# A change to a kernel

A Trainium2 kernel in raw Bass. Each change is traced through the code before it is run; then its result is given, and at the end why.

## The inputs

From the reference program:

~~~python
D_MODEL = 1024
BATCH = 1
SEQ = 128
DEPTH = 2
DEC_BATCH = 1
DEC_SEQ = 512
PAST_LEN = 256
GRID_W = 64
MIX_WIDTH = D_MODEL
ATT_WIDTH = MIX_WIDTH // 2
CONV_WIDTH = MIX_WIDTH - ATT_WIDTH
N_ATT_HEADS = 4
V_HEAD_DIM = ATT_WIDTH // N_ATT_HEADS
QK_HEAD_DIM = V_HEAD_DIM // 2
N_CONV_GROUPS = 8
CONV_K = 3
ROPE_BASE = 10000.0
D_FF = 2816
N_EXPERTS = 8
TOP_K = 2
D_FF_EXPERT = 1408
N_DENSE = (DEPTH + 1) // 2
N_MOE = DEPTH // 2
N_MOD = 6
Q_BLOCK = 128
NORM_EPS = 1e-6
IN_COLS = 3 * ATT_WIDTH + 3 * CONV_WIDTH
kernel_name = 'hybrid_diffattn_shortconv_prefix_dit_step'
_drawn_inputs = setup_inputs
def setup_inputs(seed: int = 0) -> dict:
    key = jax.random.key(seed)
    ks = jax.random.split(key, 21)
    f32 = jnp.float32
    def nrm(k, shape, s):
        return jax.random.normal(k, shape, f32) * s
    return {
        'x_prompt': nrm(ks[0], (BATCH, SEQ, D_MODEL), 1.0),
        'x_sample': nrm(ks[1], (DEC_BATCH, DEC_SEQ, D_MODEL), 1.0),
        'cache_k': nrm(ks[2], (DEC_BATCH, DEPTH, PAST_LEN, N_ATT_HEADS, 2, QK_HEAD_DIM), 1.0),
        'cache_v': nrm(ks[3], (DEC_BATCH, DEPTH, PAST_LEN, N_ATT_HEADS, V_HEAD_DIM), 1.0),
        'c': nrm(ks[4], (DEC_BATCH, D_MODEL), 1.0),
        'c_ctx': nrm(ks[5], (D_MODEL,), 1.0),
        'w_ada': nrm(ks[6], (DEPTH, D_MODEL, N_MOD * D_MODEL), 0.5 * D_MODEL ** -0.5),
        'b_ada': nrm(ks[7], (DEPTH, N_MOD * D_MODEL), 0.01),
        'norm_mix_g': 1.0 + nrm(ks[8], (DEPTH, D_MODEL), 0.02),
        'norm_ffn_g': 1.0 + nrm(ks[9], (DEPTH, D_MODEL), 0.02),
        'w_in': nrm(ks[10], (DEPTH, D_MODEL, IN_COLS), D_MODEL ** -0.5),
        'lambda_qk': nrm(ks[11], (DEPTH, 4, QK_HEAD_DIM), 0.1),
        'subln_g': 1.0 + nrm(ks[12], (DEPTH, V_HEAD_DIM), 0.02),
        'conv_w': nrm(ks[13], (DEPTH, CONV_K, CONV_WIDTH), CONV_K ** -0.5),
        'w_out': nrm(ks[14], (DEPTH, MIX_WIDTH, D_MODEL), MIX_WIDTH ** -0.5),
        'w_gu_dense': nrm(ks[15], (N_DENSE, D_MODEL, 2 * D_FF), D_MODEL ** -0.5),
        'w_down_dense': nrm(ks[16], (N_DENSE, D_FF, D_MODEL), D_FF ** -0.5),
        'w_router': nrm(ks[17], (N_MOE, D_MODEL, N_EXPERTS), D_MODEL ** -0.5),
        'w_gu_moe': nrm(ks[18], (N_MOE, N_EXPERTS, D_MODEL, 2 * D_FF_EXPERT), D_MODEL ** -0.5),
        'w_down_moe': nrm(ks[19], (N_MOE, N_EXPERTS, D_FF_EXPERT, D_MODEL), D_FF_EXPERT ** -0.5),
        'final_g': 1.0 + nrm(ks[20], (D_MODEL,), 0.02),
    }
def setup_inputs(seed=0):
    import zlib
    import numpy as np
    out = dict(_drawn_inputs(seed))
    spreads = {}
    factors = {'norm_mix_g': 2.804,
     'norm_ffn_g': 3.576,
     'subln_g': 24.885,
     'final_g': 8.812,
     'cache_k': 8.0,
     'cache_v': 8.0}
    for name, (base, spread) in spreads.items():
        noise = np.random.default_rng([zlib.crc32(name.encode()), seed]).standard_normal(out[name].shape)
        drawn = base * np.exp(spread * noise) if base else spread * noise
        out[name] = __import__('jax').numpy.asarray(drawn.astype(out[name].dtype))
    for name, factor in factors.items():
        out[name] = (out[name] * factor).astype(out[name].dtype)
    return out
~~~

## The kernel

This version passes the check below. Parts that the changes do not touch are left out, as marked.

~~~python
from contextlib import ExitStack
import concourse.bass as bass
from concourse import mybir
P = 128
D = 1024
KB = D // P
CTX, LAT, PAST = 128, 512, 256
T = CTX + LAT
HALF = T // 2
TT = T // P
NKEY = LAT + PAST
KCOLS = T + PAST
KT = KCOLS // P
LAYERS = 2
HEADS, QK, VH = 4, 64, 128
CONV_BLOCKS = 4
EXPERTS = 8
CAP = 208
ROUNDS = -(-T // CAP)
ST = -(-CAP // P)
ROWS = [min(P, CAP - P * _i) for _i in range(ST)]
FF = 1408
FB = FF // P
EPS = 1e-6
CHUNK = 8 * P
RAW, SPLIT = 6, 3
ADA_CH, IN_CH, OUT_CH, UNIT_CH = 48, 24, 8, 33
LAM_INIT = [0.8 - 0.6 * 2.718281828459045 ** (-0.3 * l) for l in range(LAYERS)]
SWAP = [(i + 16) % 32 for i in range(32)]
# ... lines 30 to 33 left out
ALU = mybir.AluOpType
ACT = mybir.ActivationFunctionType
AX = mybir.AxisListType.X
SEGMENTS = [(0, slice(0, CTX), slice(0, CTX), 0), (0, slice(CTX, HALF), slice(CTX, HALF), 1),
            (1, slice(0, HALF), slice(HALF, T), 1)]
TOKENS_OF = [(slice(0, CTX), 0), (slice(CTX, T), 1)]
def unit_groups():
    groups = []
    for c in range(2 * FB):
        groups.append((c, c, True, True, [(i, i) for i in range(KB)]))
    pieces = [(d, k) for d in range(KB) for k in range(FB)]
    for c in range(FB):
        part = [(i, *pieces[8 * c + i]) for i in range(8)]
        for d in sorted({p[1] for p in part}):
            mine = [(i, k) for i, dd, k in part if dd == d]
            groups.append((2 * FB + c, 2 * FB + d, mine[0][0] == 0, mine[-1][1] == FB - 1, mine))
    return groups
UNIT = unit_groups()
EXPERT = [("gather", i, i, None) for i in range(2)] + [("turn", i, 2 + i, None) for i in range(ST)] \
    + [("scatter", d, 4 + d, None) for d in range(KB)] + [("gu", c, 12 + c, c) for c in range(2 * FB)] \
    + [("down", k, 34, 2 * FB + k) for k in range(FB)]
EXPERT_BLOCKS = 36
EXPERT_OPERANDS = 2 + FB + ST
MORE = (ROUNDS - 1) * EXPERTS
LAST_E = EXPERTS - 1
FAR = 65536.0
def main_items():
    out = [("idx", 0, 0), ("tr", 0, 0), ("tr", 0, 1)]
    for e in range(EXPERTS):
        for c in range(2 * FB):
# ... lines 64 to 66 left out
            if e == LAST_E and c in (5, 6):
                out.append(("turn", e, c - 5))
            if e == LAST_E and 7 <= c < 7 + TT:
                out.append(("comb", e, c - 7))
# ... lines 71 to 76 left out
def main_plan():
    rows, q, g, n = [], 0, 0, 0
    for kind, e, i in main_items():
        if kind == "comb":
            rows.append((kind, e, i, None, None, None))
            continue
        c = n if kind in ("gu", "down") else None
        rows.append((kind, e, i, q, g if kind != "down" else g - (2 if i else 0), c))
        q += 1
        g += (2 if i == 0 else 0) if kind == "down" else 1
        n += c is not None
    return rows, q, g, n
MAIN, MAIN_Q, MAIN_G, MAIN_N = main_plan()
LO_BASE = [0]
for _e in range(EXPERTS):
    LO_BASE.append(LO_BASE[-1] + 2 + FB + (ST if _e == LAST_E else 0))
ADA_FIRST = [("rows", 0, 0), ("rows", 0, 1), ("turn", 0, 0), ("norm", 0, 0), ("rows", 1, 0), ("spread", 0, 0),
             ("rows", 1, 1), ("turn", 1, 0)]
ADA_BLOCK = {("rows", 0): 0, ("rows", 1): 1, ("turn", 0): 2, ("turn", 1): 3, ("norm", 0): 4, ("spread", 0): 4}
QUAD = 4
def mingle(items, groups, allowed):
    ada = [("rows", g, q) for g in groups for q in range(2)]
    spots = [i for i in range(len(items)) if allowed(i)]
    at = {}
    for n, row in enumerate(ada):
        i = n * len(spots) // len(ada)
        at.setdefault(spots[i], []).append(("ada",) + row)
        if row[2] == 1:
            at.setdefault(spots[min(i + 1, len(spots) - 1)], []).append(("ada", "turn", row[1], 0))
    out = []
    for i, item in enumerate(items):
        out.append(item)
        out += at.get(i, [])
    return out
DENSE = mingle([("unit", u, i) for u in range(2) for i in range(len(UNIT))], range(5, 9),
               lambda i: i > 1 and i % len(UNIT) < 2 * FB)
IN_KINDS = [("k", j) for j in range(4)] + [("q", j) for j in range(4)] + [("v", j) for j in range(4)] \
    + [("gc", j) for j in range(4)] + [("xin", j) for j in range(4)] + [("gb", j) for j in range(4)]
IN_SEQ = {l: [] for l in range(LAYERS)}
for _c, (_kind, _j) in enumerate(IN_KINDS):
    for _l in range(LAYERS):
        IN_SEQ[_l].append((_kind, _j))
        if _kind == "gc":
            IN_SEQ[_l].append(("turn", _j))
IN_SEQ[0] = mingle(IN_SEQ[0], range(2, 5), lambda i: i > 0)
IN_SEQ[1] = mingle(IN_SEQ[1], range(9, 12), lambda i: i > 0)
def numbered(seq):
    out, c = [], 0
    for item in seq:
        has = item[0] == "unit" and UNIT[item[2]][2] or item[0] not in ("turn", "unit", "ada")
        out.append((item, c if has else None))
        c += has
    return out, c
def blocks_of(seq):
    at, count, out = {}, 0, []
    for item in seq:
        key = item if item[0] == "ada" else (item[1], UNIT[item[2]][1])
        if key not in at:
            at[key] = count
            count += 1
        out.append(at[key])
    return out, count
IN_ITEMS = {l: numbered(IN_SEQ[l]) for l in range(LAYERS)}
DENSE_ITEMS = numbered(DENSE)
DENSE_BLOCKS = blocks_of(DENSE)
PAD = {}
def plan():
    at, n, q, g = {}, 0, 0, 0
    for l in range(LAYERS):
        items, chunks = IN_ITEMS[l]
        steps = [("ada", 0, len(ADA_FIRST), 5)] if l == 0 else []
        steps += [("norm1", 0, 2 * l, l), ("in", chunks, len(items), len(items)),
                 ("sub", 0, HEADS, None), ("out", OUT_CH, OUT_CH, OUT_CH), ("norm2", 0, 2, 1)]
# ... lines 150 to 164 left out
AT = plan()
NORM_AT = [(0, ADA_FIRST.index(("norm", 0, 0)), ADA_BLOCK["norm", 0]), AT[0, "norm2"], AT[1, "norm1"],
           AT[1, "norm2"], AT["final"]]
SPREAD_AT = [ADA_FIRST.index(("spread", 0, 0))] + [_at[1] + 1 for _at in NORM_AT[1:]]
ROWS_AT = [AT[0, "ada"][1] + ADA_FIRST.index(("rows", 0, 0))] + [
    AT[_l, _stage][1] + _i for _l, _stage, _seq in ((0, "in", IN_SEQ[0]), (0, "ffn", DENSE), (1, "in", IN_SEQ[1]))
    for _i, _item in enumerate(_seq) if _item[:2] == ("ada", "rows")]
ROWS_FIRST = [AT[0, "ada"][1] + ADA_FIRST.index(("rows", _g, _q)) for _g in range(2) for _q in range(2)]
STEPS = [(h, t, 0, CTX) if t == 0 else (h, t, CTX, NKEY) for h in range(HEADS) for t in range(TT)]
NS = len(STEPS)
def tails(i):
    return sum(nk > 512 for _, _, _, nk in STEPS[:i + 1])
TAILS = tails(NS - 1)
def hybrid_step(nc, xT, condT, ada_w, in_w, out_w, gu_w, down_w, router_w, b_ada, g_mix, g_ffn, g_fin, lam_qk,
                subln, conv_w, kcT, vc, cos, sin, ident, iota, below, moe_down_w, y, newk, newv):
    with ExitStack() as ctx:
        def sb(name, shape, dt=F32, c=ctx):
            return c.enter_context(nc.sbuf_tensor(name, shape, dt))
        def sem(name):
            return ctx.enter_context(nc.semaphore(name))
# ... lines 185 to 202 left out
        ones = sb("ones", [P, P])
# ... lines 204 to 206 left out
        fold = sb("fold", [P, 2])
# ... lines 208 to 259 left out
            ada_raw = sb("ada_raw", [P, QUAD, D], c=mix)
        att = ada_raw[:].rearrange("p a b -> p (a b)")[:, 0:HEADS * T].rearrange("p (h t) -> p h t", h=HEADS)
        lq = pr[:].rearrange("p a b c -> p (a b c)")[:, HEADS * T:].rearrange("p (l c) -> p l c", l=LAYERS)
        mrow = pT[:].rearrange("p a b -> p (a b)")[:, 0:D]
# ... lines 264 to 284 left out
            before = sb("before", [P, TT + 1, EXPERTS], c=moe)
# ... lines 286 to 293 left out
        ps = ctx.enter_context(nc.psum_tensor("ps", [P, 4, 2, 512], F32))
        S = ps[:, 0:3].rearrange("p a b c -> p a (b c)")
        PT = ps[:, 3].rearrange("p b c -> p (b c)")[:, 0:NKEY]
        OT = ps[:, 3, 1, NKEY - 512:512].rearrange("p (a b) -> p a b", a=2)
# ... lines 298 to 300 left out
        mm_done = sem("mm_done")
# ... lines 302 to 308 left out
        ones_set = sem("ones_set")
# ... lines 310 to 312 left out
        ada_full = sem("ada_full")
# ... lines 314 to 323 left out
        xn_done = sem("xn_done")
# ... lines 325 to 394 left out
        h_rows = nc.dram_tensor("h_rows", (T, D), F32, kind="Internal").ap()
        y_rows = nc.dram_tensor("y_rows", (LAST_E * CAP, D), F32, kind="Internal").ap()
        block = ctx.enter_context(nc.Block())
        count = 0
        operand = {}
        for l in range(LAYERS):
            for what, k in (("h1", KB), ("cat", KB), ("h2", KB), ("act", 2 * FB if l % 2 == 0 else 0)):
                if l % 2 and what == "h2":
                    k = 0
                operand[l, what] = count
                count += k
        @block.sync
        def _(sp):
            def load(n, src, it=0, per=0):
                if n >= RAW:
                    sp.wait_ge(lo_done, n - RAW + 1 + per * it)
                sp.dma_start(raw[:, n % RAW, :], src).then_inc(raw_full[n % RAW], 16)
            def load_cache(l):
                sp.dma_start(kT[:, :, T:KCOLS], kcT[l]).then_inc(cache_in[l], 16)
                sp.dma_start(vtok[:, TT:KT, :], vc[l]).then_inc(cache_in[l], 16)
            def quad(l, grp, q):
                return ada_w[l, KB * grp + QUAD * q:KB * grp + QUAD * (q + 1)].rearrange("c p d -> p c d")
            def load_rows(u, l, grp, q):
                sp.wait_ge(mm_done, ROWS_AT[u - 1] + 1)
                sp.dma_start(ada_raw[:], quad(l, grp, q)).then_inc(ada_full, 16)
            sp.dma_start(cond[:], condT).then_inc(cond_in, 16)
            sp.dma_start(ada_raw[:], quad(0, 0, 0)).then_inc(ada_full, 16)
            for dst, src in ((bada, b_ada), (idn, ident), (gmix, g_mix)):
                sp.dma_start(dst[:], src).then_inc(consts_in, 16)
            for kb in range(KB):
                sp.dma_start(x[:, kb, :], xT[:, kb, :]).then_inc(x_in[kb], 16)
            sp.dma_start(ada_pro[:, 0], quad(0, 0, 1)).then_inc(pro_full[0], 16)
            sp.dma_start(ada_pro[:, 1], quad(0, 1, 0)).then_inc(pro_full[1], 16)
            for hf in range(2):
                cols = slice(512 * hf, 512 * (hf + 1))
                sp.dma_start(ada_pro[:, 2, :, cols], quad(0, 1, 1)[:, :, cols]).then_inc(pro_full[2 + hf], 16)
            n, u = 0, 1
            late = [(gffn, g_ffn), (gfin, g_fin), (subg, subln), (convw, conv_w), (cos_s, cos), (sin_s, sin),
                    (wr, router_w), (iot, iota), (bel, below)]
            for l in range(LAYERS):
                w = 0
                for item, c in IN_ITEMS[l][0]:
                    if c == 2 and l == 0:
                        for dst, src in late:
                            sp.dma_start(dst[:], src).then_inc(late_in, 16)
                    if c == RAW:
# ... lines 441 to 446 left out
                        load_cache(l)
                    if item[:2] == ("ada", "rows"):
                        load_rows(u, item[2] // 6, item[2] % 6, item[3])
                        u += 1
# ... lines 451 to 460 left out
                if l % 2 == 0:
                    sp.wait_ge(alo_done, operand[l, "cat"] + KB)
                    for item, c in DENSE_ITEMS[0]:
                        if item[:2] == ("ada", "rows"):
                            load_rows(u, item[2] // 6, item[2] % 6, item[3])
                            u += 1
# ... lines 467 to 471 left out
                    def experts(first):
                        with sp.Fori(0, EXPERTS // 2) as it:
                            for c in range(2, 2 * UNIT_CH + 2):
                                u, cc = c // UNIT_CH, c % UNIT_CH
                                e = 2 * it + u
                                src = gu_w[2 * FB * (2 + e) + cc] if cc < 2 * FB else moe_down_w[e, cc - 2 * FB]
                                load(n + c, src, first + it, 2 * UNIT_CH)
# ... lines 479 to 499 left out
            sp.wait_ge(v_out, 16 * LAYERS)
        @block.tensor
        def _(pe):
            def open_block(g, it=0, per=0):
                if g >= 4:
                    pe.wait_ge(blk_free, g - 3 + per * it)
            def product(out, wsl, opnd_hi, opnd_lo, first, last):
                s, i = wsl
                whi = w_hi[:, s, i * P:(i + 1) * P]
                wlo = w_lo[:, s, i * P:(i + 1) * P]
                for w, o, f, e in ((whi, opnd_hi, first, False), (whi, opnd_lo, False, False),
                                   (wlo, opnd_hi, False, last)):
                    for hf in range(2):
                        ins = nc.tensor.matmul(out[:, hf, 0:HALF], w, o[:, hf * HALF:(hf + 1) * HALF],
                                               start=f, stop=e)
                return ins
            def project_out(l, opnd):
                n0, q0, g0 = AT[l, "out"]
                order = [4, 5, 6, 7, 0, 1, 2, 3]
                for c in range(2, OUT_CH):
                    pe.wait_ge(lo_done, n0 + c + 1)
                    open_block(g0 + c)
                    for j, k in enumerate(order):
                        ins = product(ps[:, (g0 + c) % 4], ((n0 + c) % SPLIT, k), a_hi[:, k, :], a_lo[:, k, :],
                                      j == 0, j == KB - 1)
                    ins.then_inc(mm_done, 1)
            def sums_of(g, col, parts):
                for t in range(TT):
                    for squares in parts:
                        ins = nc.tensor.matmul(ps[:, g % 4, 0, col + t:col + t + 1], squares[:, t * P:(t + 1) * P],
                                               ones[:, 0:1], start=squares is parts[0], stop=squares is parts[-1])
                ins.then_inc(mm_done, 1)
            def spread(g, d):
                for hf in range(2):
                    ins = nc.tensor.matmul(ps[:, g % 4, hf, 0:HALF], ones[:], d[:, hf * HALF:(hf + 1) * HALF],
                                           start=True, stop=True)
                ins.then_inc(mm_done, 1)
            def norm_sums(i):
                n0, q0, g0 = NORM_AT[i]
                open_block(g0)
                pe.wait_ge(ss_add, KB * (i + 1))
                sums_of(g0, 0, [ss[:], sq[:, (KB - 1) % 2, :]])
            def norm_spread(i):
                pe.wait_ge(diag_ready, i + 1)
                spread(NORM_AT[i][2], diag[:].rearrange("p t c -> p (t c)"))
            def weigh_conditions(src, g, q, first, last, arrived=()):
                for hf in range(2):
                    if arrived:
                        pe.wait_ge(arrived[hf], 16)
                    for j in range(QUAD):
                        ins = nc.tensor.matmul(ps[32 * j:32 * (j + 1), g % 4, hf, :], cs[:, QUAD * q + j, :],
                                               src[:, j, hf * 512:(hf + 1) * 512], start=first, stop=last)
                    if arrived and hf == 0:
                        ins.then_inc(half_rows, 1)
                ins.then_inc(mm_done, 1)
            def turn_rows(g, count, halves=False):
                pe.wait_ge(row_done, count)
                open_block(g)
                for j in range(KB):
                    if halves and j == KB // 2:
                        pe.wait_ge(row_done, count + 1)
                    ins = nc.tensor.matmul(ps[:, g % 4, 0, 2 * j:2 * j + 2], mrow[:, j * P:(j + 1) * P], fold[:],
                                           start=True, stop=True)
                ins.then_inc(mm_done, 1)
            def two_blocks(blocks, opnd, order, j0=0, j1=KB):
                if j0 == 0:
                    for n, g in blocks:
                        pe.wait_ge(lo_done, n + 1)
                        open_block(g)
                for j in range(j0, j1):
                    k = order[j]
                    pe.wait_ge(alo_done, opnd + j + 1)
                    for n, g in blocks:
                        ins = product(ps[:, g % 4], (n % SPLIT, k), a_hi[:, k, :], a_lo[:, k, :], j == 0, j == KB - 1)
                        if j == KB - 1:
                            ins.then_inc(mm_done, 1)
            pe.wait_ge(ones_set, 1)
            for l in range(LAYERS):
                if l == 0:
                    n0, q0, g0 = AT[l, "ada"]
                    pe.wait_ge(cs_ready, 1)
                    for kind, grp, q in ADA_FIRST:
                        g = g0 + ADA_BLOCK[kind, grp]
                        if (kind, grp, q) == ("rows", 0, 0):
                            pe.wait_ge(ada_full, 16)
                            weigh_conditions(ada_raw, g, q, True, False)
                        elif (kind, grp, q) == ("rows", 1, 1):
                            weigh_conditions(ada_pro[:, 2], g, q, False, True, pro_full[2:])
                        elif kind == "rows":
                            pe.wait_ge(pro_full[2 * grp + q - 1], 16)
                            weigh_conditions(ada_pro[:, 2 * grp + q - 1], g, q, q == 0, q == 1)
                        elif kind == "norm":
                            norm_sums(0)
                        elif kind == "spread":
                            norm_spread(0)
                        else:
                            pe.wait_ge(fold_ready, 1)
                            turn_rows(g, grp + 1, grp == 1)
                    u = 1
                else:
# ... lines 600 to 603 left out
                for b, (item, c) in enumerate(IN_ITEMS[l][0]):
                    if b < 2:
                        continue
                    kind, j = item[0], item[1]
                    if kind == "ada":
                        if item[1] == "turn":
                            turn_rows(g0 + b, item[2] + 2)
                        else:
                            open_block(g0 + b)
                            pe.wait_ge(ada_full, 16 * (u + 1))
                            weigh_conditions(ada_raw, g0 + b, item[3], True, True)
                            u += 1
                        continue
                    if kind != "turn":
                        pe.wait_ge(lo_done, n0 + c + 1)
                    open_block(g0 + b)
                    if kind == "turn":
                        pe.wait_ge(vt_ready, 4 * l + j + 1)
                        for t in range(TT):
                            ins = nc.tensor.transpose(ps[:, (g0 + b) % 4, t // 4, (t % 4) * P:(t % 4 + 1) * P],
                                                      vT[:, j, t * P:(t + 1) * P], idn[:])
                    else:
# ... lines 626 to 651 left out
                def weigh_values(i):
                    h, t, k0, nk = STEPS[i]
                    pe.wait_ge(pt_ready, l * NS + i + 1)
                    for j in range(nk // P):
                        ins = nc.tensor.matmul(OT[:, i % 2, :], pT[:, i % 2, j * P:(j + 1) * P],
                                               vtok[:, k0 // P + j, h * VH:(h + 1) * VH],
                                               start=(j == 0), stop=(j == nk // P - 1))
                    ins.then_inc(pv_done, 1)
                def turn_weights(i, j0, j1, done):
                    for j in range(j0, j1):
                        ins = nc.tensor.transpose(PT[:, j * P:(j + 1) * P], pr[:, i % 2, 0, j * P:(j + 1) * P], idn[:])
                    ins.then_inc(done, 1)
                on0, oq0, og0 = AT[l, "out"]
                order = [4, 5, 6, 7, 0, 1, 2, 3]
                def first_chunks(cs_, j0, j1):
                    for j in range(j0, j1):
                        k = order[j]
                        pe.wait_ge(alo_done, operand[l, "cat"] + j + 1)
                        for c in cs_:
                            ins = product(ps[:, (og0 + c) % 4], ((on0 + c) % SPLIT, k), a_hi[:, k, :], a_lo[:, k, :],
                                          j == 0, j == KB - 1)
                            if j == KB - 1:
                                ins.then_inc(mm_done, 1)
# ... lines 675 to 714 left out
                if l % 2 == 0:
                    two_blocks([(n0, g0), (n0 + 1, g0 + 1)], operand[l, "h2"], list(range(KB)))
                    for i, (item, c) in enumerate(DENSE_ITEMS[0]):
# ... lines 718 to 720 left out
                        if item[0] == "ada":
                            if item[1] == "turn":
                                turn_rows(g, item[2] + 2)
                            else:
                                open_block(g)
                                pe.wait_ge(ada_full, 16 * (u + 1))
                                weigh_conditions(ada_raw, g, item[3], True, True)
                                u += 1
# ... lines 729 to 773 left out
                    def scatter(g, d, u, j=0, per=None):
                        for st_ in range(ST):
                            rows = slice(0, ROWS[st_])
                            for part in (ey_hi, ey_lo):
                                for hf in range(2):
                                    ins = nc.tensor.matmul(ps[:, g % 4, hf, 0:HALF], part[rows, st_, d * P:(d + 1) * P],
                                                           selT[rows, u, st_, hf * HALF:(hf + 1) * HALF],
                                                           start=(st_ == 0 and part is ey_hi),
                                                           stop=(st_ == ST - 1 and part is ey_lo))
                        ins.then_inc(mm_done, 1)
                    def up_chunk(n, out, sums):
                        for k in range(KB):
                            whi = w_hi[:, n % SPLIT, k * P:(k + 1) * P]
                            wlo = w_lo[:, n % SPLIT, k * P:(k + 1) * P]
                            both = hg[:, k].rearrange("p a c -> p (a c)")
                            if k < KB - 1:
                                nc.tensor.matmul(sums, whi, both, start=(k == 0), stop=False)
                                nc.tensor.matmul(out, wlo, hg[:, k, 0, :], start=False, stop=False)
                            else:
                                nc.tensor.matmul(out, wlo, hg[:, k, 0, :], start=False, stop=False)
                                ins = nc.tensor.matmul(sums, whi, both, start=False, stop=True)
                        return ins
                    def down_chunk(n, g, k):
                        for st_ in range(ST):
                            for a, w in ((ea_hi, w_hi), (ea_lo, w_hi), (ea_hi, w_lo)):
                                for hf in range(2):
                                    ins = nc.tensor.matmul(
                                        ps[0:ROWS[st_], (g + st_) % 4, hf, :],
                                        a[:, k, st_ * P:st_ * P + ROWS[st_]],
                                        w[:, n % SPLIT, hf * 512:(hf + 1) * 512],
                                        start=(k == 0 and a is ea_hi and w is w_hi),
                                        stop=(k == FB - 1 and w is w_lo))
                        return ins
                    def turn_slots(slot, i, e):
                        slots = slice(i * P, i * P + ROWS[i])
                        for t in range(TT):
                            nc.tensor.transpose(ps[0:ROWS[i], slot, t // 4, (t % 4) * P:(t % 4 + 1) * P],
                                                sel[:, t, slots].bitcast(F32), idn[:])
                        for t in range(TT):
                            ins = nc.tensor.matmul(ps[0:ROWS[i], slot, 1, 256:258], sel[:, t, slots],
                                                   grouped[:, t, e, :], start=(t == 0), stop=(t == TT - 1))
                        return ins
# ... lines 816 to 903 left out
                    def experts(first):
                        with pe.Fori(0, EXPERTS // 2) as it:
                            for u in range(2):
                                expert(u, it, first + it)
# ... lines 908 to 924 left out
        def _(act):
            def split_hi(n, q, it=0, pern=0, perq=0):
                s = n % SPLIT
                act.wait_ge(raw_full[n % RAW], 16 * (n // RAW + 1) + 16 * (pern // RAW) * it)
                if q > 0:
                    act.wait_ge(mm_done, q + perq * it)
                nc.scalar.activation(w_hi[:, s, :], raw[:, n % RAW, :], ACT.Copy).then_inc(hi_done, 1)
            def square(i, kb, dst_sem=sq_done):
                m = KB * i + kb
                if i == 0:
                    act.wait_ge(x_in[kb], 16)
                else:
                    act.wait_ge(x_new, KB * (i - 1) + kb + 1)
                if m >= 2:
                    act.wait_ge(ss_add, m - 1)
                nc.scalar.activation(sq[:, m % 2, :], x[:, kb, :], ACT.Square).then_inc(dst_sem, 1)
            def root(i, width):
                n0, q0, g0 = NORM_AT[i]
                act.wait_ge(mm_done, q0 + 1)
                nc.scalar.activation(rms[:, 0, :], ps[:, g0 % 4, 0, 0:TT], ACT.Sqrt,
                                     bias=eps[:, 0:1], scale=1.0 / width).then_inc(root_done, 1)
            def modulate(i, opnd):
                l, which = i // 2, i % 2
                act.wait_ge(mod_ready, 2 * l + which + 1)
                for kb in range(KB):
# ... lines 950 to 961 left out
                    nc.scalar.activation(a_hi[:, kb, :], tt[:, kb % 2, :], ACT.Copy).then_inc(ahi_done, 1)
            def take_rows(grp, g0):
                nc.scalar.activation(mrow.rearrange("p (a b) -> p a b", a=2),
                                     ps[:, (g0 + ADA_BLOCK["rows", grp]) % 4, :, :], ACT.Copy).then_inc(row_done, 1)
            def take_half_rows(grp, g0, hf):
                nc.scalar.activation(mrow[:, 512 * hf:512 * (hf + 1)],
                                     ps[:, (g0 + ADA_BLOCK["rows", grp]) % 4, hf, :], ACT.Copy).then_inc(row_done, 1)
            act.wait_ge(cond_in, 16)
            act.wait_ge(cs_clear, 1)
            nc.scalar.activation(cs[:, :, 0:2], cond[:], ACT.Silu).then_inc(cs_ready, 1)
            for l in range(LAYERS):
                if l == 0:
                    n0, q0, g0 = AT[l, "ada"]
                    act.wait_ge(ones_set, 3)
                    for kb in range(KB):
                        square(0, kb)
                    act.wait_ge(mm_done, ROWS_FIRST[1] + 1)
                    take_rows(0, g0)
                    root(0, D)
                    act.wait_ge(mm_done, q0 + ADA_FIRST.index(("turn", 0, 0)) + 1)
                    act.wait_ge(half_rows, 1)
                    take_half_rows(1, g0, 0)
                    act.wait_ge(mm_done, ROWS_FIRST[3] + 1)
                    take_half_rows(1, g0, 1)
                    split_hi(0, 0)
                    split_hi(1, 0)
                else:
                    root(2 * l, D)
                modulate(2 * l, operand[l, "h1"])
                n0, q0, g0 = AT[l, "in"]
                for b, (item, c) in enumerate(IN_ITEMS[l][0]):
# ... lines 993 to 1013 left out
                def exponentials(m):
                    i, s = m // 2, m % 2
                    nk = STEPS[i][3]
                    act.wait_ge(max_done, 2 * l * NS + m + 1)
                    if i >= 2:
                        act.wait_ge(tr_done, l * NS + i - 1)
                    nc.scalar.activation(pr[:, i % 2, s, 0:nk], S[:, m % 3, 0:nk], ACT.Exp,
                                         bias=nbias[:, m % 4:m % 4 + 1],
                                         accum_out=rsum[:, STEPS[i][0], STEPS[i][1], s:s + 1])\
                        .then_inc(exp_done, 1)
                def take_tail(i):
                    nk = STEPS[i][3]
                    if i >= 2:
                        act.wait_ge(pv_done, l * NS + i - 1)
                    if nk > 512:
                        act.wait_ge(tr_tail, TAILS * l + tails(i))
                        nc.scalar.activation(pT[:, i % 2, 512:nk], PT[:, 512:nk], ACT.Copy).then_inc(pt_tail, 1)
                def take_transposed(i):
                    nk = STEPS[i][3]
                    act.wait_ge(tr_done, l * NS + i + 1)
                    nc.scalar.activation(pT[:, i % 2, 0:min(nk, 512)], PT[:, 0:min(nk, 512)], ACT.Copy)\
                        .then_inc(pt_ready, 1)
                def square_head(h):
                    act.wait_ge(att_ready, l * NS + (h + 1) * TT)
                    if h >= 2:
                        act.wait_ge(att_sum, HEADS * l + h - 1)
                    nc.scalar.activation(sq[:, h % 2, :], att[:, h, :], ACT.Square).then_inc(att_sq, 1)
# ... lines 1041 to 1109 left out
                    def slots_of(slot, u, i):
                        rows = slice(0, ROWS[i])
                        nc.scalar.activation(selT[rows, u, i, 0:512], ps[rows, slot, 0, :], ACT.Copy)
                        nc.scalar.activation(selT[rows, u, i, 512:T], ps[rows, slot, 1, 0:T - 512], ACT.Copy)
                        nc.scalar.activation(gsl[rows, u, i, :], ps[rows, slot, 1, 256:258], ACT.Copy)\
                            .then_inc(selT_ready, 1)
                    def gathered(slot, i):
                        nc.scalar.activation(
                            hg[:, 4 * i:4 * i + 4, 0, :].rearrange("p (a k) c -> p a k c", a=2),
                            ps[:, slot, :, 0:2 * CAP].rearrange("p a (k c) -> p a k c", k=2), ACT.Copy)\
                            .then_inc(ahi_done, 1)
                    def outputs_hi(g, u):
                        for st_ in range(ST):
                            rows = slice(0, ROWS[st_])
                            nc.scalar.activation(ey_hi[rows, st_, :].rearrange("p (a b) -> p a b", a=2),
                                                 ps[rows, (g + st_) % 4], ACT.Copy,
                                                 scale=gslot[rows, u, st_:st_ + 1]).then_inc(ahi_done, 1)
# ... lines 1127 to 1214 left out
                    def experts(first):
                        with act.Fori(0, EXPERTS // 2) as it:
                            for u in range(2):
                                expert(u, it, first + it)
# ... lines 1219 to 1230 left out
        def _(pool):
            nc.gpsimd.memset(ones[:], 1.0).then_inc(ones_set, 1)
            nc.gpsimd.memset(eps[:], EPS).then_inc(ones_set, 1)
            nc.gpsimd.memset(gsl[:], 0.0).then_inc(ones_set, 1)
            def fetch_rows(e):
                pool.wait_ge(slots_ready, e + 1)
                for st_ in range(ST):
                    nc.gpsimd.indirect_dma_start(
                        gx[0:ROWS[st_], st_, :], None, h_rows,
                        bass.IndirectOffsetOnAxis(ap=slot_row[0:ROWS[st_], st_:st_ + 1], axis=0),
                        bounds_check=T - 1, oob_is_err=False).then_inc(gx_in, 16)
            def put_rows(e):
                pool.wait_ge(ey_ready, ST * (e + 1))
                for st_ in range(ST):
                    r0 = e * CAP + st_ * P
                    nc.gpsimd.dma_start(y_rows[r0:r0 + ROWS[st_], :], ey[0:ROWS[st_], st_, :]).then_inc(yg_out, 16)
            def fetch_outputs(places, experts, done):
                for t in range(TT):
                    for o in range(2):
                        if 2 * t + o == 5:
                            pool.wait_ge(done, 16 * (2 * t + o))
                        nc.gpsimd.indirect_dma_start(
                            yab[:, o, t, :], None, y_rows[0:experts * CAP, :],
                            bass.IndirectOffsetOnAxis(ap=places[:, o, t:t + 1], axis=0),
                            bounds_check=experts * CAP - 1, oob_is_err=False).then_inc(done, 16)
# ... lines 1256 to 1287 left out
        def _(dve):
            chain = [0]
            def link(ins):
                chain[0] += 1
                ins.then_inc(dve_step, 1)
                dve.wait_ge(dve_step, chain[0])
            def split_lo(n, it=0, pern=0):
                s = n % SPLIT
                dve.wait_ge(hi_done, n + 1 + pern * it)
                nc.vector.tensor_tensor(w_lo[:, s, :], raw[:, n % RAW, :], w_hi[:, s, :].bitcast(F32), ALU.subtract)\
                    .then_inc(lo_done, 1)
            def lo_part(dst, full, hi, done):
                dve.wait_ge(ahi_done, done)
                nc.vector.tensor_tensor(dst, full, hi.bitcast(F32), ALU.subtract).then_inc(alo_done, 1)
            def reciprocal_root(i):
                dve.wait_ge(root_done, i + 1)
                link(nc.vector.reciprocal(rms[:, 0, :], rms[:, 0, :]))
                diagonal(diag[:], 0).then_inc(diag_ready, 1)
            def diagonal(dst, h):
                return nc.vector.tensor_tensor(dst, idn[:].unsqueeze(1).broadcast_to([P, TT, P]),
                                               rms[:, h, :].unsqueeze(2).broadcast_to([P, TT, P]), ALU.mult)
            def halves(a):
                return a.rearrange("p (a b) -> p a b", a=2)
            def norm(i, opnd, between=None):
                if i:
                    reciprocal_root(i)
                g = NORM_AT[i][2]
                dve.wait_ge(mm_done, SPREAD_AT[i] + 1)
                for kb in range(KB):
                    if kb >= 2:
                        dve.wait_ge(h_done, KB * i + kb - 1)
                    nc.vector.tensor_tensor(halves(st[:, kb % 2, :]), halves(x[:, kb, :]), ps[:, g % 4, :, 0:HALF],
                                            ALU.mult).then_inc(xn_done, 1)
                    if kb == 1 and between:
                        between()
                    if kb == KB - 1:
                        dve.wait_ge(xn_done, KB * (i + 1))
                        dve.sem_inc(blk_free, 1)
                    if kb and i != 3:
                        lo_part(a_lo[:, kb - 1, :], tt[:, (kb - 1) % 2, :], a_hi[:, kb - 1, :], opnd + kb)
                if i != 3:
                    lo_part(a_lo[:, KB - 1, :], tt[:, (KB - 1) % 2, :], a_hi[:, KB - 1, :], opnd + KB)
            def residual(l, g, gate, d, x_sem=None):
                for n, (hf, cols, toks, c) in enumerate(SEGMENTS):
                    ins = nc.vector.scalar_tensor_tensor(x[:, d, toks], ps[:, g % 4, hf, cols],
                                                         mods[:, l, gate * KB + d, c:c + 1], x[:, d, toks],
                                                         op0=ALU.mult, op1=ALU.add)
                ins.then_inc(blk_free, 1)
                if x_sem is not None:
                    dve.wait_ge(blk_free, g + 1)
                    dve.sem_inc(x_sem, 1)
            def modulation(l, grp, g, q):
                dve.wait_ge(mm_done, q + 1)
                mine = mods[:, l, grp * KB:(grp + 1) * KB, :]
                col = ps[:, g % 4, 0, 0:2 * KB].rearrange("p (c j) -> p c j", j=2)
                link(nc.vector.tensor_tensor(
                    mine, col,
                    bada[:, l, grp * KB:(grp + 1) * KB].unsqueeze(2).broadcast_to([P, KB, 2]), ALU.add))
                dve.sem_inc(blk_free, 1)
                if grp % 3 == 1:
                    w = grp // 3
                    nc.vector.scalar_tensor_tensor(gains[:, l, w], mine, 1.0,
                                                   (gmix, gffn)[w][:, l, :].unsqueeze(2).broadcast_to([P, KB, 2]),
                                                   op0=ALU.add, op1=ALU.mult).then_inc(mod_ready, 1)
            def modulation_item(item, g, q):
                _, kind, grp, q_ = item
                if kind == "turn":
                    modulation(grp // 6, grp % 6, g, q)
                    return
                dve.wait_ge(mm_done, q + 1)
                rows = mrow.rearrange("p (a b) -> p a b", a=2)
                if q_ == 0:
                    link(nc.vector.tensor_copy(rows, ps[:, g % 4]))
# ... lines 1361 to 1365 left out
            def lambda_sums(l):
                link(nc.vector.tensor_tensor(lp[:, 0:QK], lq[:, l, 0:QK], lq[:, l, QK:2 * QK], ALU.mult))
                link(nc.vector.tensor_tensor(lp[:, QK:], lq[:, l, 2 * QK:3 * QK], lq[:, l, 3 * QK:], ALU.mult))
                nc.vector.tensor_reduce(lsum[:, l, :], lp[:].rearrange("p (a b) -> p a b", a=2), AX, ALU.add)\
                    .then_inc(lam_sum, 1)
                link(nc.vector.tensor_scalar(subgs[:, l:l + 1], subg[:, l:l + 1], 1.0 - LAM_INIT[l], None,
                                             ALU.mult))
            def token_numbers():
                link(nc.vector.tensor_tensor(lp[:], iot[:, 0:P], idn[:], ALU.mult))
                link(nc.vector.tensor_reduce(pcol[:], lp[:], AX, ALU.add))
                nc.vector.tensor_scalar(tokf[:], iot[:, 0:TT], float(P), pcol[:, 0:1], ALU.mult, ALU.add)\
                    .then_inc(tok_set, 1)
            nc.vector.memset(cs[:], 0.0).then_inc(cs_clear, 1)
            dve.wait_ge(consts_in, 16 * 3)
            link(nc.vector.tensor_tensor(fold[:], idn[:, 0:2], idn[:, 32:34], ALU.add))
            link(nc.vector.tensor_tensor(fold[:], fold[:], idn[:, 64:66], ALU.add))
            nc.vector.tensor_tensor(fold[:], fold[:], idn[:, 96:98], ALU.add).then_inc(fold_ready, 1)
            for l in range(LAYERS):
                if l == 0:
                    n0, q0, g0 = AT[l, "ada"]
                    dve.wait_ge(row_done, 1)
                    dve.sem_inc(blk_free, 1)
                    modulation(l, 0, g0 + ADA_BLOCK["turn", 0], q0 + ADA_FIRST.index(("turn", 0, 0)))
                    reciprocal_root(0)
                    def first_gains():
                        dve.wait_ge(row_done, 3)
                        dve.sem_inc(blk_free, 1)
                        split_lo(0)
                        modulation(0, 1, AT[0, "ada"][2] + ADA_BLOCK["turn", 1],
                                   AT[0, "ada"][1] + ADA_FIRST.index(("turn", 1, 0)))
                        split_lo(1)
                norm(2 * l, operand[l, "h1"], first_gains if l == 0 else None)
                n0, q0, g0 = AT[l, "in"]
                lat = slice(CTX, T)
                swp, cv = tt[:, 1, 0:LAT], tt[:, 0, :]
                for b, (item, c) in enumerate(IN_ITEMS[l][0]):
                    kind, j = item[0], item[1]
                    if kind == "ada":
                        modulation_item(item, g0 + b, q0 + b)
                        continue
                    if kind == "turn":
                        dve.wait_ge(mm_done, q0 + b + 1)
                        for t0, t1, bank in ((0, 4, 0), (4, TT, 1)):
                            ins = nc.vector.tensor_copy(vtok[:, t0:t1, j * VH:(j + 1) * VH],
                                                        ps[:, (g0 + b) % 4, bank, 0:(t1 - t0) * P]
                                                        .rearrange("p (t e) -> p t e", e=VH))
                        link(ins)
# ... lines 1413 to 1462 left out
                def row_max(m):
                    if m >= 2 * NS:
                        return
                    dve.wait_ge(scores_done if m % 2 else scores_even, l * NS + m // 2 + 1)
                    nc.vector.tensor_reduce(nbias[:, m % 4:m % 4 + 1], S[:, m % 3, 0:STEPS[m // 2][3]], AX, ALU.max,
                                            negate=True).then_inc(max_done, 1)
                def take_output(i):
                    h, t, _, _ = STEPS[i]
                    dve.wait_ge(pv_done, l * NS + i + 1)
                    nc.vector.tensor_copy(att[:, h, t * P:(t + 1) * P], OT[:, i % 2, :]).then_inc(att_ready, 1)
                def sum_head(h):
                    dve.wait_ge(att_sq, HEADS * l + h + 1)
                    nc.vector.tensor_reduce(ssq[:, h, :], sq[:, h % 2, :].rearrange("p (t c) -> p t c", c=VH), AX, ALU.add)\
                        .then_inc(att_sum, 1)
# ... lines 1477 to 1506 left out
                def scale_head(h):
                    each = att[:, h, :].rearrange("p (t c) -> p t c", c=VH)
                    nc.vector.tensor_tensor(each, each, rms[:, h, :].unsqueeze(2).broadcast_to([P, TT, VH]), ALU.mult)\
                        .then_inc(att_norm, 1)
# ... lines 1511 to 1561 left out
                else:
                    rn, rq, rg = AT[l, "route"]
                    def token_rows(b):
                        dve.wait_ge(ht_done, (0 if b == 1 else b - 2) + 1)
                        dve.sem_inc(blk_free, 1)
# ... lines 1567 to 1614 left out
                    nc.vector.tensor_copy(most_i[:], most[:]).then_inc(most_ready, 1)
                    def selection(e, count):
                        nc.vector.tensor_copy(rcol[:], rank[:, :, e]).then_inc(rcol_set, 1)
                        dve.wait_ge(rcol_set, count + 1)
                        for t in range(TT):
                            ins = nc.vector.tensor_scalar(sel[:, t, :], iot[:], rcol[:, t:t + 1], None, ALU.is_equal)
                        ins.then_inc(sel_ready, 1)
                    def gathered_lo(slot, i, done):
                        dve.wait_ge(ahi_done, done)
                        four = slice(4 * i, 4 * i + 4)
                        nc.vector.tensor_tensor(
                            hg[:, four, 1, :].rearrange("p (a k) c -> p a k c", a=2),
                            ps[:, slot, :, 0:2 * CAP].rearrange("p a (k c) -> p a k c", k=2),
                            hg[:, four, 0, :].bitcast(F32).rearrange("p (a k) c -> p a k c", a=2),
                            ALU.subtract).then_inc(alo_done, 1)
                        dve.wait_ge(alo_done, done)
                        dve.sem_inc(blk_free, 1)
                    def slot_gates(u):
                        nc.vector.tensor_tensor(gslot[:, u, :], gsl[:, u, :, 0], gsl[:, u, :, 1], ALU.add)\
                            .then_inc(gslot_ready, 1)
# ... lines 1635 to 1787 left out
                    def experts(first):
                        with dve.Fori(0, EXPERTS // 2) as it:
                            for u in range(2):
                                expert(u, it, first + it)
# ... lines 1792 to 1822 left out
def kernel(**inputs):
# ... lines 1824 to 1826 left out
    def arr(a):
        return np.ascontiguousarray(a)
    def cols(w):
        *lead, k, n = w.shape
        w = w.reshape(*lead, k // P, P, n // P, P)
        r = len(lead)
        return arr(w.transpose(*range(r), r + 2, r + 1, r, r + 3)).reshape(*lead, n // P, P, k)
    I = {k: np.asarray(v) for k, v in inputs.items()}
# ... lines 1835 to 1838 left out
    ada = arr(I["w_ada"].reshape(LAYERS, KB, P, 6, D).transpose(0, 3, 1, 2, 4)).reshape(LAYERS, ADA_CH, P, D)
# ... lines 1840 to 1853 left out
    def feat(a):
        a = a.reshape(*a.shape[:-1], -1, P)
        return arr(np.moveaxis(a, -1, 0))
# ... lines 1857 to 1859 left out
    row, col = (pos // 64).astype(np.float32), (pos % 64).astype(np.float32)
# ... lines 1861 to 1878 left out
    args = [nc.dram_tensor(n, a.shape, mybir.dt.from_np(a.dtype), kind="ExternalInput").ap()
            for n, a in arrays.items()]
    outs = [("y", (P, KB, T)), ("newk", (LAYERS, P, HEADS, CTX)), ("newv", (LAYERS, P, HEADS, CTX))]
    args += [nc.dram_tensor(n, s, F32, kind="ExternalOutput").ap() for n, s in outs]
# ... lines 1883 to 1889 left out
~~~

## The check

Each version is built for the chip and then run in the instruction-level simulator with its race detector on. The run must end, and the outputs must be finite and agree with the reference within bounds. A version can fail by a data race, a semaphore race, a deadlock, NaN or inf, wrong values, a read of memory that it has not written, or a refusal by the build. The simulator fills memory that was never written with NaN and refuses most reads of bytes that still belong to an earlier tile. The race detector takes semaphore waits and drains, with what follows from them, as order. Queue order serves between TensorE's matmuls and transposes, except in the row-tile case below; on another engine it does not order a compute instruction's write after an earlier compute instruction's read, whatever the distance. It also counts as data races, when nothing orders them, two engines on one PSUM bank and 32-partition quadrant, reads included; two matmuls from different row tiles of one tiling mode into one bank and quadrant; and two Pool instructions in which different Q7 cores both read or both write the same 16 partitions, the cores being counted from each operand's start partition. A wait on an engine's compute instruction covers its earlier compute instructions. Most reads of SBUF or PSUM bytes last written under another tensor's name are refused, padding included.

## Change 1, to the kernel above

~~~diff
--- before.py
+++ after.py
@@ -90,10 +90,12 @@
 LO_BASE = [0]
 for _e in range(EXPERTS):
     LO_BASE.append(LO_BASE[-1] + 2 + FB + (ST if _e == LAST_E else 0))
-ADA_FIRST = [("rows", 0, 0), ("rows", 0, 1), ("turn", 0, 0), ("norm", 0, 0), ("rows", 1, 0), ("spread", 0, 0),
+ADA_FIRST = [("rows", 0, 0), ("norm", 0, 0), ("rows", 0, 1), ("spread", 0, 0), ("rows", 1, 0), ("turn", 0, 0),
              ("rows", 1, 1), ("turn", 1, 0)]
-ADA_BLOCK = {("rows", 0): 0, ("rows", 1): 1, ("turn", 0): 2, ("turn", 1): 3, ("norm", 0): 4, ("spread", 0): 4}
+ADA_BLOCK = {("rows", 0): 1, ("rows", 1): 2, ("turn", 0): 3, ("turn", 1): 3, ("norm", 0): 4, ("spread", 0): 4}
 QUAD = 4
+KEEP_BUSY = {("rows", 0, 0): 40, ("norm", 0, 0): 4, ("rows", 0, 1): 2, ("spread", 0, 0): 0, ("rows", 1, 0): 8,
+             ("turn", 0, 0): 0, ("rows", 1, 1): 2, ("turn", 1, 0): 2}
 def mingle(items, groups, allowed):
     ada = [("rows", g, q) for g in groups for q in range(2)]
     spots = [i for i in range(len(items)) if allowed(i)]
@@ -418,11 +420,11 @@
                 sp.wait_ge(mm_done, ROWS_AT[u - 1] + 1)
                 sp.dma_start(ada_raw[:], quad(l, grp, q)).then_inc(ada_full, 16)
             sp.dma_start(cond[:], condT).then_inc(cond_in, 16)
-            sp.dma_start(ada_raw[:], quad(0, 0, 0)).then_inc(ada_full, 16)
             for dst, src in ((bada, b_ada), (idn, ident), (gmix, g_mix)):
                 sp.dma_start(dst[:], src).then_inc(consts_in, 16)
             for kb in range(KB):
                 sp.dma_start(x[:, kb, :], xT[:, kb, :]).then_inc(x_in[kb], 16)
+            sp.dma_start(ada_raw[:], quad(0, 0, 0)).then_inc(ada_full, 16)
             sp.dma_start(ada_pro[:, 0], quad(0, 0, 1)).then_inc(pro_full[0], 16)
             sp.dma_start(ada_pro[:, 1], quad(0, 1, 0)).then_inc(pro_full[1], 16)
             for hf in range(2):
@@ -536,7 +538,8 @@
                 ins.then_inc(mm_done, 1)
             def norm_sums(i):
                 n0, q0, g0 = NORM_AT[i]
-                open_block(g0)
+                if i:
+                    open_block(g0)
                 pe.wait_ge(ss_add, KB * (i + 1))
                 sums_of(g0, 0, [ss[:], sq[:, (KB - 1) % 2, :]])
             def norm_spread(i):
@@ -552,13 +555,16 @@
                     if arrived and hf == 0:
                         ins.then_inc(half_rows, 1)
                 ins.then_inc(mm_done, 1)
+            def keep_busy(g, count):
+                for _ in range(count):
+                    nc.tensor.matmul(ps[:, g % 4, 1, 0:P], ones[:], ones[:], start=True, stop=True)
             def turn_rows(g, count, halves=False):
                 pe.wait_ge(row_done, count)
                 open_block(g)
                 for j in range(KB):
                     if halves and j == KB // 2:
                         pe.wait_ge(row_done, count + 1)
-                    ins = nc.tensor.matmul(ps[:, g % 4, 0, 2 * j:2 * j + 2], mrow[:, j * P:(j + 1) * P], fold[:],
+                    ins = nc.tensor.matmul(ps[:, g % 4, int(halves), 2 * j:2 * j + 2], mrow[:, j * P:(j + 1) * P], fold[:],
                                            start=True, stop=True)
                 ins.then_inc(mm_done, 1)
             def two_blocks(blocks, opnd, order, j0=0, j1=KB):
@@ -579,6 +585,8 @@
                     n0, q0, g0 = AT[l, "ada"]
                     pe.wait_ge(cs_ready, 1)
                     for kind, grp, q in ADA_FIRST:
+                        spread_done = (kind, grp, q) in ADA_FIRST[ADA_FIRST.index(("spread", 0, 0)) + 1:]
+                        keep_busy(g0 + ADA_BLOCK["turn" if spread_done else "norm", 0], KEEP_BUSY[kind, grp, q])
                         g = g0 + ADA_BLOCK[kind, grp]
                         if (kind, grp, q) == ("rows", 0, 0):
                             pe.wait_ge(ada_full, 16)
@@ -975,9 +983,9 @@
                     act.wait_ge(ones_set, 3)
                     for kb in range(KB):
                         square(0, kb)
+                    root(0, D)
                     act.wait_ge(mm_done, ROWS_FIRST[1] + 1)
                     take_rows(0, g0)
-                    root(0, D)
                     act.wait_ge(mm_done, q0 + ADA_FIRST.index(("turn", 0, 0)) + 1)
                     act.wait_ge(half_rows, 1)
                     take_half_rows(1, g0, 0)
@@ -1336,10 +1344,10 @@
                 if x_sem is not None:
                     dve.wait_ge(blk_free, g + 1)
                     dve.sem_inc(x_sem, 1)
-            def modulation(l, grp, g, q):
+            def modulation(l, grp, g, q, bank=0):
                 dve.wait_ge(mm_done, q + 1)
                 mine = mods[:, l, grp * KB:(grp + 1) * KB, :]
-                col = ps[:, g % 4, 0, 0:2 * KB].rearrange("p (c j) -> p c j", j=2)
+                col = ps[:, g % 4, bank, 0:2 * KB].rearrange("p (c j) -> p c j", j=2)
                 link(nc.vector.tensor_tensor(
                     mine, col,
                     bada[:, l, grp * KB:(grp + 1) * KB].unsqueeze(2).broadcast_to([P, KB, 2]), ALU.add))
@@ -1383,16 +1391,16 @@
             for l in range(LAYERS):
                 if l == 0:
                     n0, q0, g0 = AT[l, "ada"]
+                    reciprocal_root(0)
                     dve.wait_ge(row_done, 1)
                     dve.sem_inc(blk_free, 1)
                     modulation(l, 0, g0 + ADA_BLOCK["turn", 0], q0 + ADA_FIRST.index(("turn", 0, 0)))
-                    reciprocal_root(0)
                     def first_gains():
                         dve.wait_ge(row_done, 3)
                         dve.sem_inc(blk_free, 1)
                         split_lo(0)
                         modulation(0, 1, AT[0, "ada"][2] + ADA_BLOCK["turn", 1],
-                                   AT[0, "ada"][1] + ADA_FIRST.index(("turn", 1, 0)))
+                                   AT[0, "ada"][1] + ADA_FIRST.index(("turn", 1, 0)), 1)
                         split_lo(1)
                 norm(2 * l, operand[l, "h1"], first_gains if l == 0 else None)
                 n0, q0, g0 = AT[l, "in"]
~~~

### Trace

1. The diff, hunk by hunk.
 - `ADA_FIRST` is reordered to rows00, norm, rows01, spread, rows10, turn0, rows11, turn1 (indices 0 to 7). `ADA_BLOCK` moves rows0 to block 1, rows1 to 2, turn0 to 3; turn1 stays at 3, norm and spread stay at 4. `KEEP_BUSY` is new.
 - SP: the first `ada_raw` load moves behind the constants and x.
 - `norm_sums(0)` no longer calls `open_block`.
 - `keep_busy` is new: matmuls of `ones` into bank 1, columns 0:128, of a slot, with no increment. `turn_rows` writes bank `int(halves)`.
 - The prologue calls `keep_busy` before each item.
 - ACT: `root(0, D)` moves before `take_rows`.
 - `modulation` takes a bank argument.
 - DVE: `reciprocal_root(0)` moves first; the second modulation uses bank 1.

2. Counts of `mm_done`. `plan` is partly left out, but it starts with `at, n, q, g = {}, 0, 0, 0` and its first step is `("ada", 0, len(ADA_FIRST), 5)`, so q0 = 0 and g0 = 0. Each of the eight items increments once; `keep_busy` adds none. Values: rows00 gives 1, norm 2, rows01 3, spread 4, rows10 5, turn0 6, rows11 7, turn1 8. `NORM_AT[0]` becomes (0, 1, 4), `SPREAD_AT[0]` 3, `ROWS_FIRST` [0, 2, 4, 6], `ROWS_AT[0]` 0. All waits derive from these: `root` waits for 2, `take_rows` 3, norm 4, the modulation of group 0 6, the second half of rows1 7, the second modulation 8. They match.

3. Can the new order deadlock? PE finishes rows00 on `cs_ready` and `ada_full`; norm waits `ss_add` 8, fed by the eight ACT squares, which now precede `root` directly. (The `ss_add` producer is left out; its inputs do not move.) PE then runs rows01 on `pro_full[0]`. ACT `root` needs 2, already given, and raises `root_done`. DVE reaches `reciprocal_root(0)` first, before its `row_done` wait, and raises `diag_ready`; spread proceeds. ACT `take_rows` has 3 and raises `row_done` 1. PE passes rows10, then turn0 on `fold_ready` and `row_done` 1. ACT gets 6, then `half_rows` from rows11, giving `row_done` 2; mark 7 gives 3. turn1 waits 2 and then 3. DVE's modulation 0 waits 6, norm waits 4, `first_gains` waits `row_done` 3 and `mm_done` 8. Its `split_lo(0)` needs `hi_done` 1 from `split_hi(0, 0)`, which follows the half copies. No cycle appears.

4. Would keeping `open_block(4)` have mattered? It waits `blk_free` 1, which DVE raises only after `reciprocal_root(0)`, itself downstream of norm. The `if i:` skip avoids that cycle. Is slot 0 then free without the wait? Block 0 is no longer used, so only `keep_busy` on PE has touched slot 0; nothing else reads it.

5. `keep_busy` targets. The index `ADA_BLOCK["turn" if spread_done else "norm", 0]` parses as the tuple ("turn" or "norm", 0). Items 0 to 3 give block 4, slot 0; items 4 to 7 give block 3, slot 3. Both use bank 1, 512 bytes of a 2 KiB bank.
 - First trip: 40 matmuls into slot 0 bank 1 while nothing else reads PSUM.
 - Before norm: 4, same bank, while norm sums go to bank 0.
 - Before rows01: 2 into slot 0 bank 1 while ACT `root` may be reading `ps[:, g0 % 4, 0, 0:TT]`, slot 0 bank 0. Does this collide? The Trainium skill's PSUM page says that accesses to different banks run clean, so this closes.
 - Spread then writes both banks of slot 0. Bank 0 was read by `root`, and `diag_ready` follows `root_done`; bank 1 was written only by PE in order.

6. After spread, DVE norm reads both banks of slot 0. Is any later filler still there? Item 4 and on have `spread_done` true, so fillers go to slot 3. Before rows10: 8 into slot 3 bank 1, unread. turn0 writes slot 3 bank 0. Before rows11 and turn1, 2 each into slot 3 bank 1, while DVE's modulation 0 reads slot 3 bank 0: separate banks again. turn1 has `halves` true, so it writes bank 1, also while modulation 0 may read bank 0. The second modulation reads bank 1 after 8, and PE order puts every filler before that increment. Later turns have `halves` false and `modulation` defaults to bank 0, agreeing.

7. Accumulation. Rows0 accumulates in slot 1 over rows00 and rows01, rows1 in slot 2 over rows10 and rows11. Between the pairs PE writes only slots 0 and 3. The skill's PSUM page says a first matmul clears bits over its own bank and quadrants, so the partial sums survive; norm in slot 0 bank 0 is not cleared by bank 1 fillers either. All prologue matmuls contract 128 partitions, so no different row tiles meet.

8. Readers of slots 1 and 2. `take_rows` reads slot 1 after 3, with PE elsewhere. `take_half_rows(1, g0, 0)` reads slot 2 bank 0 after `half_rows` while PE writes slot 2 bank 1; the other half is read after 7. `mrow` is rewritten only after 6, so turn0 has finished reading it.

9. Slot reuse. DVE raises `blk_free` in order: 1 after `row_done` 1 (slot 1 read), 2 after modulation 0 (slot 3 bank 0), 3 after `row_done` 3 (slot 2), 4 after modulation 1 (slot 3 bank 1), 5 at norm's end (slot 0). Blocks continue at 5: block 5 in slot 1 waits 2, block 6 in slot 2 waits 3, block 7 in slot 3 waits 4, block 8 in slot 0 waits 5. Each wait comes at or after the needed increment. Still five increments, so later numbering holds.

10. New early reads of `ones`. `keep_busy` comes after `pe.wait_ge(ones_set, 1)`, and the first Pool instruction is the `ones` memset carrying the first increment. The three memsets share that semaphore on one queue; a wait on an earlier one is met by that one, and the wait itself has not changed. `ones` as fp32 stationary with fp32 moving is the form `spread` uses with `diag`; `ones` is also legal as moving data.

11. Moved operands. `root` reads `eps` after `ones_set` 3, which ACT waits before the squares. DVE's `diagonal` reads `idn` after `consts_in` 48. DVE's read of x is ordered through `root_done`, behind ACT's eight `x_in` waits. `rms` passes ACT to DVE by `root_done`, and `link` orders the reciprocal before the diagonal. The moved SP load keeps its own `ada_full` 16, and the reload waits `mm_done` 1.

12. Forecast: no fault found. The riskiest new access is the filler and turn1 in slot 3 beside DVE's read of turn0; `int(halves)` and the `1` passed to `modulation` keep them in separate banks. The left-out lines of `plan` and the Pool program carry the remaining doubt. A pass is expected.

Verdict before the run: it passes the check (chance of passing: 91 in 100).

### Result

The version passed the check. It also gave the right result on a Trainium2 chip.

## Why change 1 passed

A near version failed with a data race:

~~~text
PsumBankConflict: PSUM bank conflict (core 0): DVE READ(ps) and the earlier PE WRITE(ps) both use PSUM bank 1, partitions 0-31, and nothing orders them: the earlier instruction is PE instruction #100 and engine DVE is only synchronized with PE instructions through #98.
Prior Instruction I-1730 :  PE Matmult out=[dt.float32@ps_set+896:[[4096, 128], [1, 128]]] in=[dt.float32@ones_set:[[128, 128], [1, 128]], dt.float32@ones_set:[[128, 128], [1, 128]]] start_tensor_calc=True stop_tensor_calc=True tile_size=(128, 128) tile_position=(0, 0) 
[cut]
~~~

From that version to this one:

~~~diff
--- before.py
+++ after.py
@@ -558,5 +558,5 @@
             def keep_busy(g, count):
                 for _ in range(count):
-                    nc.tensor.matmul(ps[:, g % 4, 1, 384:512], ones[:], ones[:], start=True, stop=True)
+                    nc.tensor.matmul(ps[:, g % 4, 1, 0:P], ones[:], ones[:], start=True, stop=True)
             def turn_rows(g, count, halves=False):
                 pe.wait_ge(row_done, count)
@@ -586,5 +586,6 @@
                     pe.wait_ge(cs_ready, 1)
                     for kind, grp, q in ADA_FIRST:
-                        keep_busy(g0 + ADA_BLOCK["norm", 0], KEEP_BUSY[kind, grp, q])
+                        spread_done = (kind, grp, q) in ADA_FIRST[ADA_FIRST.index(("spread", 0, 0)) + 1:]
+                        keep_busy(g0 + ADA_BLOCK["turn" if spread_done else "norm", 0], KEEP_BUSY[kind, grp, q])
                         g = g0 + ADA_BLOCK[kind, grp]
                         if (kind, grp, q) == ("rows", 0, 0):
~~~

The weak place is the filler in `keep_busy` beside DVE's norm, which reads both banks of slot 0 through `ps[:, g % 4, :, 0:HALF]`. For norm 0 DVE waits for the spread and, through `modulation(l, 0, ...)`, for turn0 (`mm_done` 6). Nothing orders its first two reads (kb 0 and 1) with the fillers before rows11 and turn1; its later reads come after `first_gains`, which waits for `mm_done` 8.

The near version always passed `ADA_BLOCK["norm", 0]`, slot 0. Its message names a PE matmul of `ones` by `ones` at `ps_set+896`, which is 512 + 384: bank 1, columns 384:512. If the matmuls are counted from 1 with the printed `KEEP_BUSY`, turn0 ends at 40+8+4+10+2+8+2+8+8+8 = 98. So #100 is likely the second filler before rows11. The message as shown prints only the PE instruction, but in the printed code the only DVE read of slot 0 bank 1 before the wait for `mm_done` 8 is norm's. Norm's columns 0:320 do not overlap 384:512, but the Trainium skill's PSUM page and the message both go by bank and quadrant.

`spread_done` keeps it right: from the item after spread, fillers go to slot 3 bank 1. There turn0 and modulation 0 use bank 0; turn1 writes bank 1 in PE order, and modulation 1 reads it only after `mm_done` 8. Moving the columns to `0:P` alone would have left the same bank in conflict (not run).

The trace in hindsight. Step 6 decided it: after spread the fillers leave slot 0 for slot 3, and turn1 with modulation 1 uses bank 1 while modulation 0 uses bank 0. Step 5 had fixed which slot each filler takes.

Recounted: `mm_done` 1 to 8, `SPREAD_AT[0]` 3, and five `blk_free` increments, with block 5 waiting for 2 and block 8 for 5, all hold. Steps 2, 3 and 9 lean on left-out lines of `plan`, of the `ss_add` producer and of later blocks; the pass settles those doubts for the checker, and the stated chip run gave the right result.

To carry over. When filler matmuls with no increment are added to a PSUM slot, check every later read of that bank by another engine against the last matmul it waits for; separate columns of one bank and quadrant do not separate the engines.
